# A change to a kernel

A Trainium2 kernel in Tile. Each change is traced through the code before it is run; then its result is given, and at the end why.

## The inputs

From the reference program:

~~~python
D_MODEL = 1024
BATCH = 1
SEQ = 512
DEPTH = 2
CTX_LEN = 256
GRID_W = 64
EPS = 1e-6
N_MOD = 6
N_HEADS = 8
N_KV_HEADS = 2
GQA_GROUP = N_HEADS // N_KV_HEADS
HEAD_DIM = 64
WINDOW = 128
ATTN_BLOCK = 128
ATTN_W = N_HEADS * HEAD_DIM
KV_W = N_KV_HEADS * HEAD_DIM
ROPE_BASE = 10000.0
ROPE_FREQS = HEAD_DIM // 4
POOL_SIZES = (2, 4, 8, 16)
POOL_GROUP_W = 64
POOL_W = len(POOL_SIZES) * POOL_GROUP_W
SGU_CHUNK = 128
SGU_GROUPS = 4
SGU_W = 256
SGU_GROUP_W = SGU_W // SGU_GROUPS
N_BRANCH = 3
Q_OFF = 0
K_OFF = Q_OFF + ATTN_W
V_OFF = K_OFF + KV_W
POOL_OFF = V_OFF + KV_W
SGU_U_OFF = POOL_OFF + POOL_W
SGU_V_OFF = SGU_U_OFF + SGU_W
GATE_OFF = SGU_V_OFF + SGU_W
IN_W = GATE_OFF + N_BRANCH * D_MODEL
PEER_HEADS = 8
PEER_KEYS = 128
PEER_EXPERTS = PEER_KEYS * PEER_KEYS
PEER_KEY_DIM = 256
PEER_HALF = PEER_KEY_DIM // 2
PEER_TOPK = 16
PEER_BLOCK = 128
kernel_name = "hybrid_dit_window_attn_pool_sgu_peer"
_drawn_inputs = setup_inputs
def setup_inputs(seed: int = 0) -> dict:
    key = jax.random.key(seed)
    ks = jax.random.split(key, 24)
    nrm = jax.random.normal
    f32 = jnp.float32
    L, D = DEPTH, D_MODEL
    return {
        "x": nrm(ks[0], (BATCH, SEQ, D), f32),
        "c": nrm(ks[1], (BATCH, D), f32),
        "ctx": nrm(ks[2], (BATCH, CTX_LEN, D), f32),
        "c_ctx": nrm(ks[3], (D,), f32),
        "w_mod": nrm(ks[4], (L, D, N_MOD * D), f32) * (0.5 * D ** -0.5),
        "b_mod": 0.02 * nrm(ks[5], (L, N_MOD * D), f32),
        "g_mix": 1.0 + 0.02 * nrm(ks[6], (L, D), f32),
        "g_ffn": 1.0 + 0.02 * nrm(ks[7], (L, D), f32),
        "w_in": nrm(ks[8], (L, D, IN_W), f32) * D ** -0.5,
        "attn_sink": 0.5 * nrm(ks[9], (L, N_HEADS), f32),
        "pool_w": nrm(ks[10], (L, len(POOL_SIZES), POOL_GROUP_W, POOL_GROUP_W), f32) * POOL_GROUP_W ** -0.5,
        "pool_scale": 1.0 + 0.02 * nrm(ks[11], (L, POOL_W), f32),
        "sgu_w": nrm(ks[12], (L, SGU_GROUPS, SGU_CHUNK, SGU_CHUNK), f32) * SGU_CHUNK ** -0.5,
        "sgu_b": 1.0 + 0.02 * nrm(ks[13], (L, SGU_GROUPS, SGU_CHUNK), f32),
        "w_br_attn": nrm(ks[14], (L, ATTN_W, D), f32) * ATTN_W ** -0.5,
        "w_br_pool": nrm(ks[15], (L, POOL_W, D), f32) * POOL_W ** -0.5,
        "w_br_sgu": nrm(ks[16], (L, SGU_W, D), f32) * SGU_W ** -0.5,
        "w_out": nrm(ks[17], (L, D, D), f32) * D ** -0.5,
        "peer_wq": nrm(ks[18], (L, D, PEER_HEADS * PEER_KEY_DIM), f32) * D ** -0.5,
        "peer_subkeys": nrm(ks[19], (L, PEER_HEADS, 2, PEER_KEYS, PEER_HALF), f32) * PEER_HALF ** -0.5,
        "peer_u": nrm(ks[20], (L, PEER_EXPERTS, D), f32) * D ** -0.5,
        "peer_v": 0.5 * nrm(ks[21], (L, PEER_EXPERTS, D), f32),
        "g_final": 1.0 + 0.02 * nrm(ks[22], (D,), f32),
    }
def setup_inputs(seed=0):
    import zlib
    import numpy as np
    out = dict(_drawn_inputs(seed))
    spreads = {}
    factors = {'g_mix': 4.432,
     'g_ffn': 25.352,
     'attn_sink': 8.0,
     'pool_scale': 5.971,
     'sgu_b': 19.228,
     'g_final': 8.028}
    for name, (base, spread) in spreads.items():
        noise = np.random.default_rng([zlib.crc32(name.encode()), seed]).standard_normal(out[name].shape)
        drawn = base * np.exp(spread * noise) if base else spread * noise
        out[name] = jnp.asarray(drawn.astype(out[name].dtype))
    for name, factor in factors.items():
        out[name] = (out[name] * factor).astype(out[name].dtype)
    return out
~~~

## The kernel

This version passes the check below. Parts that the changes do not touch are left out, as marked.

~~~python
from contextlib import ExitStack
import numpy as np
import concourse.bass as bass
import concourse.tile as tile
from concourse import mybir
from concourse._compat import with_exitstack
F32 = mybir.dt.float32
F32R = mybir.dt.float32r
F16 = mybir.dt.float16
I32 = mybir.dt.int32
U32 = mybir.dt.uint32
AF = mybir.ActivationFunctionType
ALU = mybir.AluOpType
AX = mybir.AxisListType
PSUM = bass.MemoryType.PSUM
DRAM = bass.MemoryType.DRAM
P = 128
D = 1024
NCH = D // P
SEQ = 512
CTX = 256
DEPTH = 2
EPS = 1e-6
NEG = -1e30
FLOW = -3.0e38
NM = 48
NEXP = P * P
SHUF = [(i + 16) % 32 for i in range(32)]
SLOTS = 128
NCAND = 136
GT = 32
GI = 4
GATHERED = (0, 96)
BRANCHES = ((1, "wbrP", 2), (2, "wbrS", 2), (0, "wbrA", 4))
RESIDENT = (28, 36)
RAW = (3, 5)
VRAW = ((5, 2), (5, 3))
class Background:
    def __init__(self):
        self.jobs = []
        self.busy = False
        self.in_order = False
    def add(self, gen, rate):
        job = [gen, rate, 0.0]
        self.jobs.append(job)
        return job
    def step(self, job):
        self.busy = True
        if next(job[0], self) is self:
            self.jobs.remove(job)
        self.busy = False
    def tick(self):
        if self.busy:
            return
        for job in list(self.jobs):
            job[2] += job[1]
            while job[2] >= 1.0 and job in self.jobs:
                job[2] -= 1.0
                self.step(job)
    def drain(self, job):
        while job in self.jobs:
            self.step(job)
@with_exitstack
def tile_backbone(ctx: ExitStack, tc: tile.TileContext, A, out, dbg=None):
    nc = tc.nc
    pe, dve, act, pool, sp = nc.tensor, nc.vector, nc.scalar, nc.gpsimd, nc.sync
    cp = ctx.enter_context(tc.tile_pool(name="const", bufs=1))
    dr = ctx.enter_context(tc.tile_pool(name="scratch", bufs=1, space=DRAM))
    bg = Background()
    A["vf"] = A["v"].rearrange("l i j d -> (l i j) d")
    def const(name, shape, dt, src):
        t = cp.tile(shape, dt, name=name)
        sp.dma_start(t, src)
        return t
    ident = const("ident", [P, P], F32, A["k_ident"])
    identR = cp.tile([P, P], F32R, name="identR")
    dve.tensor_copy(identR, ident)
    mask = cp.tile([P, 384], F32R, name="mask")
    with tc.tile_pool(name="tmp", bufs=1) as tmp:
        mask32 = tmp.tile([P, 384], F32, name="mask32")
        sp.dma_start(mask32, A["k_mask"])
        dve.tensor_copy(mask, mask32)
    io2 = cp.tile([P, P, 2], F16, name="io2")
    pool.iota(io2, pattern=[[1, P], [0, 2]], base=0, channel_multiplier=0, allow_small_or_imprecise_dtypes=True)
    io8 = cp.tile([P, 16, 8], F16, name="io8")
    pool.iota(io8, pattern=[[1, 16], [0, 8]], base=0, channel_multiplier=0, allow_small_or_imprecise_dtypes=True)
    ones = cp.tile([P, P], F32, name="ones")
    dve.memset(ones, 1.0)
    xT = cp.tile([P, NCH, SEQ], F32, name="xT")
    kcz = cp.tile([P, 2, 2, CTX], F32R, name="kcz")
    dve.memset(kcz.rearrange("p a b t -> p (a b t)").bitcast(F32), 0.0)
    vc = cp.tile([P, 2, P], F32, name="vc")
    gains = const("gains", [P, 5, NCH], F32, A["gains"])
    mod = [cp.tile([P, 2, NM], F32, name=f"mod{l}") for l in range(DEPTH)]
    bm = const("bm", [P, DEPTH, NM], F32, A["bmod"])
    cD = dr.tile([P, NCH, CTX], F32, name="cD")
    ctx_right = ExitStack()
    def load_silu(pl):
        silu = pl.tile([P, 2, D], F32, name="silu", tag="silu", bufs=1)
        sp.dma_start(silu, bass.AP(tensor=A["cond"].tensor, offset=A["cond"].offset, ap=[[0, P], [1, 2 * D]]))
        act.activation(silu, silu, AF.Silu)
        return silu
    def mod_load(pl, l, o, bufs):
        w = pl.tile([P, D], F32, name="wm", tag="wm", bufs=bufs)
        sp.dma_start(w, A["wmodT"][l, o])
        return w
    def mod_col(pl, silu, l, o, w, cd):
        j = pl.tile([P, D], F32, name="mj", tag="mj", bufs=1)
        dve.tensor_tensor_reduce(out=j, in0=w, in1=silu[:, cd], op0=ALU.mult, op1=ALU.add, scale=1.0,
                                 scalar=bm[:, l, o:o + 1], accum_out=mod[l][:, cd, o:o + 1])
    def mod_finish(l, cd, part):
        m = mod[l][:, cd]
        if part == 1:
            dve.scalar_tensor_tensor(m[:, 8:16], m[:, 8:16], 1.0, gains[:, l], op0=ALU.add, op1=ALU.mult)
        else:
            dve.tensor_scalar(m[:, 16:24], m[:, 16:24], 0.5, None, op0=ALU.mult)
            dve.scalar_tensor_tensor(m[:, 32:40], m[:, 32:40], 1.0, gains[:, 2 + l], op0=ALU.add, op1=ALU.mult)
    def mods_pe(pl, ps, l, conds):
        for g in range(16):
            o = 16 + 2 * g
            w = pl.tile([P, NCH, 256], F32, name="wmn", tag="wmn", bufs=1)
            sp.dma_start(w, A["wmodN"][g])
            p = ps.tile([P, 256], F32, name="pmod", tag="mm")
            for c in range(NCH):
                pe.matmul(p[:2], conds[:, c], w[:, c], start=c == 0, stop=c == NCH - 1)
            r = pl.tile([2, 256], F32, name="rmod", tag="rmod", bufs=2)
            act.copy(r, p[:2])
            yield
            t = ps.tile([P, 2, 2], F32, name="tmod", tag="po", bufs=1)
            for k in range(2):
                pe.transpose(t[:, k], r[:, k * P:(k + 1) * P], ident[:2, :2])
            dve.tensor_tensor(mod[l][:, :, o:o + 2], t.rearrange("p k c -> p c k"),
                              bm[:, l:l + 1, o:o + 2].to_broadcast([P, 2, 2]), op=ALU.add)
            yield
        for cd in range(2):
            mod_finish(l, cd, 2)
    def mods_dve(pl, silu):
        for o in range(8, 16):
            mod_col(pl, silu, 0, o, mod_load(pl, 0, o, 5), 0)
            yield
        mod_finish(0, 0, 1)
        for o in range(NM):
            conds = (1, 0) if o < 16 else (0,)
            w = mod_load(pl, 1, o, 5)
            for cd in conds:
                mod_col(pl, silu, 1, o, w, cd)
                yield
            if o in (15, 47):
                for cd in conds:
                    mod_finish(1, cd, 1 if o == 15 else 2)
    turn = [0.0, 0.5]
    rawp = [None, 0, 0]
    def raw_pool(es, bufs, parts=2):
        rawp[:] = [es.enter_context(tc.tile_pool(name="wr", bufs=1)), bufs, parts]
    def sub_engine():
        turn[0] += turn[1]
        if turn[0] >= 1.0:
            turn[0] -= 1.0
            return dve
        return pool
    def load_split(src, n, own):
        raw = rawp[0].tile([P, n], F32, name="wraw", tag="wraw", bufs=rawp[1])
        sp.dma_start(raw, src)
        hp_, bufs = (own, 1) if own else (rawp[0], rawp[2])
        hi = hp_.tile([P, n], F32R, name="whi", tag="whi", bufs=bufs)
        lo = hp_.tile([P, n], F32R, name="wlo", tag="wlo", bufs=bufs)
        act.copy(hi, raw)
        sub_engine().tensor_tensor(lo, raw, hi.bitcast(F32), op=ALU.subtract)
        return hi, lo
    class Weights:
        def __init__(self, srcs, ahead=1, own=None):
            self.srcs = list(srcs)
            self.own = own
            self.ready = [load_split(*self.srcs.pop(0), own) for _ in range(ahead)]
        def take(self):
            if self.srcs:
                self.ready.append(load_split(*self.srcs.pop(0), self.own))
            got = self.ready.pop(0)
            bg.tick()
            return got
    def split(hi, lo, src):
        act.copy(hi, src)
        dve.tensor_tensor(lo, src, hi.bitcast(F32), op=ALU.subtract)
    def mm3(ps, wh, wl, xh, xl):
        n = len(wh)
        for i in range(n):
            pe.matmul(ps, wh[i], xh[i], start=i == 0, stop=False)
            pe.matmul(ps, wh[i], xl[i], start=False, stop=False)
        for i in range(n):
            pe.matmul(ps, wl[i], xh[i], start=False, stop=i == n - 1)
    def chunks(t, n=NCH, w=P):
        return [t[:, i * w:(i + 1) * w] for i in range(n)]
    def rsqrt(v, wk, n):
        r = wk.tile([P, n], F32, name="nr", tag="nr", bufs=2)
        t = wk.tile([P, n], F32, name="nt", tag="nt", bufs=2)
        dve.tensor_scalar(t.bitcast(I32), v.bitcast(I32), 1, None, op0=ALU.arith_shift_right)
        dve.tensor_scalar(r.bitcast(I32), t.bitcast(I32), -1.0, float(0x5F3759DF), op0=ALU.mult, op1=ALU.add)
        for _ in range(4):
            dve.scalar_tensor_tensor(t, r, -0.5, r, op0=ALU.mult, op1=ALU.mult)
            dve.tensor_tensor(t, t, v, op=ALU.mult)
            dve.scalar_tensor_tensor(r, t, 1.5, r, op0=ALU.add, op1=ALU.mult)
        return r
    def rstd_bc(x, T, wk, ps, nt):
        nb = T // P
        gram = ps.tile([P, nb, P], F32, name="ngram", tag="mm")
        v = wk.tile([P, nb], F32, name="nv", tag="nv", bufs=1)
        for c in range(NCH):
            for b in range(nb):
                s = x[c][:, b * P:(b + 1) * P]
                pe.matmul(gram[:, b], s, s, start=c == 0 and b == 0, stop=c == NCH - 1 and b == nb - 1)
        for b in range(nb):
            j = wk.tile([P, P], F32, name="nj", tag="nj", bufs=1)
            dve.tensor_tensor_reduce(out=j, in0=gram[:, b], in1=ident, op0=ALU.mult, op1=ALU.add, scale=1.0 / D,
                                     scalar=EPS, accum_out=v[:, b:b + 1])
        r = rsqrt(v, wk, nb)
        dg = wk.tile([P, nb, P], F32, name="ndg", tag="at", bufs=nt)
        for b in range(nb):
            dve.tensor_scalar(dg[:, b], ident, r[:, b:b + 1], None, op0=ALU.mult)
        bc = ps.tile([P, T], F32, name="nbc", tag="mm")
        pe.matmul(bc, ones, dg.rearrange("p b t -> p (b t)"), start=True, stop=True)
        return bc
    def modulate(x, T, m, base, hp, wk, ps, nt, into=None):
        bc = rstd_bc(x, T, wk, ps, nt)
        h = None
        if into is None:
            h = hp.tile([P, 2, NCH, T], F32R, name="h", tag="h", bufs=1)
            into = parts(h)
        for c in range(NCH):
            t = wk.tile([P, T], F32, name="nx", tag="at", bufs=nt)
            dve.scalar_tensor_tensor(t, x[c], m[:, base + 8 + c:base + 9 + c], bc, op0=ALU.mult, op1=ALU.mult)
            sh = m[:, base + c:base + c + 1]
            act.activation(into[0][c], t, AF.Identity, bias=sh)
            dve.scalar_tensor_tensor(into[1][c], t, sh, into[0][c].bitcast(F32), op0=ALU.add, op1=ALU.subtract)
        return h
    def parts(h):
        return [h[:, 0, c] for c in range(NCH)], [h[:, 1, c] for c in range(NCH)]
    def proj(ps, ws, hh, hl, T):
        wh, wl = ws.take()
        p = ps.tile([P, T], F32, name="pj", tag="mm")
        mm3(p, chunks(wh), chunks(wl), hh, hl)
        return p
    def zero_padded(kz, src):
        for k in range(2):
            r = slice(64 * k, 64 * k + 64)
            split(kz[r, k, 0], kz[r, k, 1], src[r])
    def values(ps, l, hh, hl, nb, vN, gv):
        nv = P if gv is None else 384
        pt = []
        for _ in range(nb // 2):
            pc = ps.tile([P, 1024], F32, name="pvv", tag="pc", bufs=2)
            pt += [pc[:, :nv], pc[:, 512:512 + nv]]
        for c2 in range(NCH // 2):
            cc = slice(2 * c2, 2 * c2 + 2)
            raw = rawp[0].tile([P, 2, nv], F32, name="wvr", tag="wraw", bufs=rawp[1])
            sp.dma_start(raw, A["wvs"][l][:, cc, :nv])
            wh = rawp[0].tile([P, 2, nv], F32R, name="wvh", tag="whi", bufs=rawp[2])
            wl = rawp[0].tile([P, 2, nv], F32R, name="wvl", tag="wlo", bufs=rawp[2])
            split(wh, wl, raw)
            for k in range(2):
                c = 2 * c2 + k
                for b in range(nb):
                    s = slice(b * P, (b + 1) * P)
                    pe.matmul(pt[b], hh[c][:, s], wh[:, k], start=c == 0, stop=False)
                    pe.matmul(pt[b], hl[c][:, s], wh[:, k], start=False, stop=False)
                    pe.matmul(pt[b], hh[c][:, s], wl[:, k], start=False, stop=c == NCH - 1)
        for b in range(nb):
            act.copy(vN[:, b], pt[b][:, :P])
            if gv is not None:
                act.activation(gv[:, b], pt[b][:, P:], AF.Gelu_apprx_tanh)
    def ctx_keys_values(l, x, pl, ps, nt):
        into = [pl.tile([P, NCH, CTX], F32R, name="hc", tag=tg) for tg in ("yp", "yF")]
        hh, hl = [[t[:, c] for c in range(NCH)] for t in into]
        modulate(x, CTX, mod[l][:, 1], 0, None, pl, ps, nt, into=(hh, hl))
        kc = pl.tile([P, CTX], F32, name="kc", tag="rs", bufs=2)
        act.copy(kc, proj(ps, Weights([(A["winT"][l, 0], D)]), hh, hl, CTX))
        zero_padded(kcz, kc)
        values(ps, l, hh, hl, 2, vc, None)
    def mixer(l, x, lat, start=None, clear=None, before_attention=None, after_attention=None, finish=None):
        T = SEQ if lat else CTX
        nb = T // P
        m = mod[l][:, 0 if lat else 1]
        with ExitStack() as es:
            raw_pool(es, 3, 2 if lat else 3)
            pl = es.enter_context(tc.tile_pool(name="mx", bufs=1))
            ps = es.enter_context(tc.tile_pool(name="mps", bufs=3, space=PSUM))
            NAT = 4
            h = modulate([x[:, c] for c in range(NCH)], T, m, 0, pl, pl, ps, NAT)
            hh, hl = parts(h)
            if start is not None:
                start(pl, ps)
            def wbr(br, wn, nk):
                return [s_ for o in range(NCH) for s_ in ((A["winT"][l, 9 + br * NCH + o], D), (A[wn][l, o], nk * P))]
            ws = Weights([(A["winT"][l, o], D) for o in (7, 8, 5, 6)] + wbr(*BRANCHES[0]) + [(A["winT"][l, 0], D)]
                         + [s_ for g in range(4) for s_ in [(A["winT"][l, 1 + g], D)] + wbr(*BRANCHES[1])[4 * g:4 * g + 4]]
                         + wbr(*BRANCHES[2])
                         + [(A["wout"][l, o], D) for o in range(NCH)])
            vN = pl.tile([P, nb, P], F32, name="vN") if lat else vc
            uv = pl.tile([P, 2, 2 * T], F32, name="uv", tag="yF")
# ... lines 299 to 301 left out
            for i in range(2):
                act.activation(u[:, i], proj(ps, ws, hh, hl, T), AF.Gelu_apprx_tanh)
            vs = pl.tile([P, nb], F32, name="vs")
            for b in range(nb):
                j = pl.tile([P, 256], F32, name="vj", tag="rs", bufs=2)
# ... lines 307 to 312 left out
            sw = pl.tile([P, 4, P], F32, name="sw")
            sp.dma_start(sw, A["sguT"][l])
            sb = pl.tile([P, 2, P], F32, name="sb")
            for i in range(2):
                for k in range(2):
                    sp.dma_start(sb[64 * k:64 * k + 64, i], bass.AP(
                        tensor=A["sgub"].tensor, offset=A["sgub"].offset + (l * 4 + 2 * i + k) * P, ap=[[0, 64], [1, P]]))
            ys = pl.tile([P, 2, 2, T], F32R, name="ys", tag="ys")
            for i in range(2):
                p = ps.tile([P, nb, P], F32, name="pm", tag="mm")
                for b in range(nb):
                    for k in range(2):
                        g = 2 * i + k
                        pe.matmul(p[64 * k:64 * k + 64, b], gv[:, b, 64 * g:64 * g + 64], sw[:, g], start=True, stop=True)
                t = pl.tile([P, T], F32, name="yt", tag="tt", bufs=3)
                dve.tensor_tensor(t.rearrange("p (b q) -> p b q", b=nb), p, sb[:, i:i + 1].to_broadcast([P, nb, P]), op=ALU.add)
                dve.tensor_tensor(t, t, u[:, i], op=ALU.mult)
                split(ys[:, 0, i], ys[:, 1, i], t)
            pw = pl.tile([P, 2, P], F32, name="pw")
            dve.memset(pw, 0.0)
            for i in range(2):
                for k in range(2):
                    sp.dma_start(pw[64 * k:64 * k + 64, i, 64 * k:64 * k + 64], A["poolw"][l, 2 * i + k])
            psc = pl.tile([P, 2], F32, name="psc")
            sp.dma_start(psc, A["pscale"][l])
            yp = pl.tile([P, 2, 2, T], F32R, name="yp", tag="yp")
            W = T + 16
            for i in range(2):
                z = pl.tile([P, W], F32, name="z", tag="at", bufs=NAT)
                pool.memset(z[:, :8], 0.0)
                pool.memset(z[:, 8 + T:], 0.0)
                act.copy(z[:, 8:8 + T], proj(ps, ws, hh, hl, T))
                inv = pl.tile([P, T], F32, name="inv", tag="rs", bufs=2)
                sp.dma_start(inv, A["k_invl" if lat else "k_invc"][:, i])
                prev, s = z, 1
                for lev in range(2 * i + 2):
                    nxt = pl.tile([P, W], F32, name="zw", tag="at", bufs=NAT)
# ... lines 350 to 359 left out
                        pool.memset(nxt[part, W - q:W], 0.0)
                        pool.tensor_tensor(nxt[part, q:W - q], prev[part, 0:W - 2 * q], prev[part, 2 * q:W], op=ALU.add)
                    prev, s = nxt, 2 * s
                d = pl.tile([P, T], F32, name="pd", tag="tt", bufs=3)
                pool.tensor_tensor(d, prev[:, 8:8 + T], inv, op=ALU.mult)
                pool.tensor_tensor(d, d, z[:, 8:8 + T], op=ALU.subtract)
                p = ps.tile([P, T], F32, name="pp", tag="mm")
                pe.matmul(p, pw[:, i], d, start=True, stop=True)
                t = pl.tile([P, T], F32, name="pt", tag="tt", bufs=3)
                act.mul(t, p, psc[:, i:i + 1])
                split(yp[:, 0, i], yp[:, 1, i], t)
            mg = pl.tile([P, NCH, T], F32, name="mg", tag="mg", bufs=1)
            def branch(br, wn, nk):
                if br == 0:
                    yh = pl.tile([P, 4, T], F32R, name="yh", tag="yp")
                    yl = pl.tile([P, 4, T], F32R, name="yl", tag="ys")
                    for k in range(4):
                        split(yh[:, k], yl[:, k], yF[:, k])
                    y = [yh[:, k] for k in range(4)], [yl[:, k] for k in range(4)]
                else:
                    yy = yp if br == 1 else ys
                    y = [yy[:, 0, k] for k in range(2)], [yy[:, 1, k] for k in range(2)]
                for o in range(NCH):
                    pg = proj(ps, ws, hh, hl, T)
                    th = pl.tile([P, T], F32, name="th", tag="tt", bufs=3)
                    act.activation(th, pg, AF.Tanh, scale=0.5)
                    wh, wl = ws.take()
                    pb = ps.tile([P, T], F32, name="pb", tag="mm")
                    mm3(pb, chunks(wh, nk), chunks(wl, nk), *y)
                    if br == 1:
                        dve.scalar_tensor_tensor(mg[:, o], th, 1.0, pb, op0=ALU.add, op1=ALU.mult)
                    else:
                        t = pl.tile([P, T], F32, name="mt", tag="tt", bufs=3)
                        dve.scalar_tensor_tensor(t, th, 1.0, pb, op0=ALU.add, op1=ALU.mult)
                        pool.tensor_tensor(mg[:, o], mg[:, o], t, op=ALU.add)
                    yield
            def whole(steps):
                for _ in steps:
                    pass
            whole(branch(*BRANCHES[0]))
            second = branch(*BRANCHES[1])
            if clear is not None:
                clear()
            at = es.enter_context(tc.tile_pool(name="att", bufs=1))
            if lat:
                cos = at.tile([P, T], F32, name="cos")
                sp.dma_start(cos, A["k_cos"])
                sin = at.tile([P, T], F32, name="sin")
                sp.dma_start(sin, A["k_sin"])
            def rope(t):
                s = pl.tile([P, T], F32, name="rs", tag="rs", bufs=2)
                dve.stream_shuffle(s, t, SHUF)
                pool.tensor_tensor(s, s, sin, op=ALU.mult)
                dve.tensor_tensor(t, t, cos, op=ALU.mult)
                dve.tensor_tensor(t, t, s, op=ALU.add)
            kT = at.tile([P, T], F32, name="kT", tag="qT", bufs=2)
            act.copy(kT, proj(ps, ws, hh, hl, T))
            if lat:
                rope(kT)
                kz = at.tile([P, 2, 2, T], F32R, name="kz")
                dve.memset(kz.rearrange("p a b t -> p (a b t)").bitcast(F32), 0.0)
                zero_padded(kz, kT)
            else:
                zero_padded(kcz, kT)
            if before_attention is not None:
                before_attention(pl, at, ps, NAT)
            sk = at.tile([P, 8], F32, name="sk")
            sp.dma_start(sk, bass.AP(tensor=A["sink"].tensor, offset=A["sink"].offset + l * 8, ap=[[0, P], [1, 8]]))
            nsk = at.tile([P, 8], F32, name="nsk")
            dve.tensor_scalar(nsk, sk, -1.0, None, op0=ALU.mult)
            yF = pl.tile([P, 4, T], F32, name="yF", tag="yF")
            for g in range(4):
                q = at.tile([P, T], F32, name="qT", tag="qT", bufs=2)
                act.mul(q, proj(ps, ws, hh, hl, T), 0.125)
                if lat:
                    rope(q)
                qs2 = at.tile([P, 2, T], F32R, name="qs2", tag="qs2", bufs=2)
                split(qs2[:, 0], qs2[:, 1], q)
                po = ps.tile([P, T], F32, name="po", tag="po", bufs=1)
                for b in range(nb):
                    if (g * nb + b) % (nb // 2) == 0:
                        next(second)
                    qs = slice(b * P, (b + 1) * P)
                    b0, b1 = (max(b - 1, 0), min(b + 2, nb)) if lat else (0, 0)
                    nw = (b1 - b0) * P
                    mo = (b0 - b + 1) * P
                    segs = [(vN, j, (j - b0) * P) for j in range(b0, b1)] + [(vc, j, nw + j * P) for j in range(2)]
                    pr = []
                    for kv in range(2):
                        hd = 4 * kv + g
                        s = pl.tile([P, nw + CTX], F32, name="s", tag="at", bufs=NAT)
                        st = at.tile([P, 4], F32, name="st", tag="st", bufs=6)
                        pc = ps.tile([P, 1024], F32, name="pc", tag="pc", bufs=2)
                        def scores(o, kz_, last):
                            pe.matmul(o, qs2[:, 0, qs], kz_[:, 0], start=True, stop=False)
                            pe.matmul(o, qs2[:, 0, qs], kz_[:, 1], start=False, stop=False)
                            pe.matmul(o, qs2[:, 1, qs], kz_[:, 0], start=False, stop=last)
                        if lat:
                            pw_ = pc[:, 512 - nw:512]
                            scores(pw_, kz[:, kv, :, b0 * P:b1 * P], False)
                            pe.matmul(pw_, identR, mask[:, mo:mo + nw], start=False, stop=True)
                        scores(pc[:, 512:512 + CTX], kcz[:, kv], True)
                        sc = pc[:, 512 - nw:512 + CTX]
                        dve.tensor_reduce(st[:, 0:1], sc, axis=AX.X, op=ALU.max, negate=True)
                        dve.tensor_tensor(st[:, 0:1], st[:, 0:1], nsk[:, hd:hd + 1], op=ALU.min)
                        act.activation(s, sc, AF.Exp, bias=st[:, 0:1], accum_out=st[:, 1:2])
                        act.activation(st[:, 2:3], sk[:, hd:hd + 1], AF.Exp, bias=st[:, 0:1])
                        dve.tensor_tensor(st[:, 1:2], st[:, 1:2], st[:, 2:3], op=ALU.add)
                        dve.reciprocal(st[:, 1:2], st[:, 1:2])
                        dg = at.tile([P, P], F32, name="dg", tag="dg", bufs=4)
                        dve.tensor_scalar(dg, ident, st[:, 1:2], None, op0=ALU.mult)
                        pr.append((s, dg))
                    for n0 in range(0, len(segs), 2):
                        sg = segs[n0:n0 + 2]
                        pt = ps.tile([P, 2, 2, P], F32, name="ptp", tag="mm")
# ... lines 475 to 478 left out
                        sT = pl.tile([P, 2, 2, P], F32, name="sT", tag="rs", bufs=2)
# ... lines 480 to 489 left out
            mr = pl.tile([P, 2, NCH, T], F32R, name="mr", tag="h")
# ... lines 491 to 493 left out
            for o in range(NCH):
                wh, wl = ws.take()
                p = ps.tile([P, T], F32, name="pw_", tag="mm")
# ... lines 497 to 500 left out
    def retrieval(pk, ps, l, h, T, R, sc, nsc, own=None):
        nb = T // P
        hh, hl = parts(h)
        R += [dict(sf=pk.tile([P, 2, 16, 8], F16, name=f"sf{b}"), ts=pk.tile([P, 16, 8], F32, name=f"ts{b}"),
                  tp=pk.tile([P, 16, 8], U32, name=f"tp{b}"), si=pk.tile([P, 2, 16, 8], U32, name=f"si{b}")) for b in range(nb)]
        ws = Weights([(A["wq"][l, n], D) for n in range(16)], 0, own)
        for hd in range(8):
            sbk = pk.tile([P, 2, P], F32, name="sbk", tag="sbk", bufs=2)
            sp.dma_start(sbk, A["subk"][l][:, 2 * hd:2 * hd + 2])
            sv = [pk.tile([P, 2, 16], F32, name="sv", tag=f"sv{b}", bufs=2) for b in range(nb)]
            for p_ in range(2):
                wh, wl = ws.take()
                pq = ps.tile([P, T], F32, name="pq", tag="mm")
                mm3(pq, chunks(wh), chunks(wl), hh, hl)
                q = pk.tile([P, T], F32, name="q", tag="q", bufs=2)
                act.copy(q, pq)
                s = ps.tile([P, nb, P], F32, name="sc", tag=sc, bufs=nsc)
                for b in range(nb):
                    pe.matmul(s[:, b], q[:, b * P:(b + 1) * P], sbk[:, p_], start=True, stop=True)
                for b in range(nb):
                    s2 = pk.tile([P, P], F32, name="s2", tag="s2", bufs=2)
                    si = R[b]["si"][:, p_, :, hd]
                    v = sv[b][:, p_]
                    dve.max(v[:, 0:8], s[:, b])
                    dve.max_index(si[:, 0:8], v[:, 0:8], s[:, b])
                    dve.match_replace(s2, in_to_replace=v[:, 0:8], in_values=s[:, b], imm_value=FLOW)
                    dve.max(v[:, 8:16], s2)
                    dve.max_index(si[:, 8:16], v[:, 8:16], s2)
                if p_ == 0:
                    yield
            for b in range(nb):
                cand = pk.tile([P, NCAND], F32, name="cand", tag="cand", bufs=2)
                v1, v2 = sv[b][:, 0], sv[b][:, 1]
                dve.tensor_tensor(cand[:, :P].rearrange("p (a b) -> p a b", a=8),
                                  v1[:, 0:8].unsqueeze(2).to_broadcast([P, 8, 16]),
                                  v2[:, None, :].to_broadcast([P, 8, 16]), op=ALU.add)
                dve.tensor_scalar(cand[:, P:], v1[:, 8:16], v2[:, 0:1], None, op0=ALU.add)
                c2 = pk.tile([P, NCAND], F32, name="c2", tag="c2", bufs=2)
                ts, tp = R[b]["ts"][:, :, hd], R[b]["tp"][:, :, hd]
                dve.max(ts[:, 0:8], cand)
                dve.max_index(tp[:, 0:8], ts[:, 0:8], cand)
                dve.match_replace(c2, in_to_replace=ts[:, 0:8], in_values=cand, imm_value=FLOW)
                dve.max(ts[:, 8:16], c2)
                dve.max_index(tp[:, 8:16], ts[:, 8:16], c2)
            yield
    def experts(pk, r, nk=16):
        def sm(name, dt=F32, bufs=1):
            return pk.tile([P, SLOTS], dt, name=name, tag=name, bufs=bufs)
# ... lines 549 to 561 left out
        for n, (pos, nm) in enumerate(((a_, "ri"), (b_, "rj"))):
            t = sm(nm)
            for k0 in range(0, 16, nk):
                ks = slice(k0, k0 + nk)
                oh = pk.tile([P, nk, 16, 8], F16, name="loh", tag="loh", bufs=1)
# ... lines 567 to 577 left out
        z = pk.tile([P, 8], F32, name="zz", tag="zz", bufs=2)
# ... lines 579 to 582 left out
    gp = ctx.enter_context(tc.tile_pool(name="gat", bufs=1))
    g4 = [None]
    NG4 = 4
    def gather_prepare(pk, ps, l, r, h, t0, n, slot, nk=16):
        ri, rj, e = experts(pk, r, nk)
        b = dict(n=n, t0=t0, hN=gp.tile([P, D], F32, name="hN", tag=f"hN{slot}"),
                 idx=gp.tile([P, SLOTS], I32, name="idx", tag=f"idx{slot}"),
                 gate=gp.tile([P, SLOTS], F32, name="gate", tag=f"gate{slot}"), dots=gp.tile([P, SLOTS], F32, name="dots", tag="dots"))
        f = pk.tile([P, SLOTS], F32, name="f", tag="hf", bufs=1)
# ... lines 592 to 594 left out
        for half in range(2):
            pt = ps.tile([P, 4, P], F32, name="ph", tag="mm")
# ... lines 597 to 602 left out
    def gather(blocks):
        def rows(table, b, s):
            g = g4[0].tile([P, D], F32, name="g4", tag="g4", bufs=NG4)[:b["n"]]
            pool.indirect_dma_start(out=g, out_offset=None, in_=A[table],
                                    in_offset=bass.IndirectOffsetOnAxis(ap=b["idx"][:b["n"], s:s + 1], axis=0))
            return g
        lag = NG4 - 2
        for b in blocks:
            hN, dots, gate = (b[k][:b["n"]] for k in ("hN", "dots", "gate"))
            for table in ("u", "vf"):
                got = [rows(table, b, s) for s in range(lag)]
                for s in range(SLOTS):
                    if s + lag < SLOTS:
                        got.append(rows(table, b, s + lag))
                    g = got.pop(0)
                    w = gate[:, s:s + 1]
                    if table == "u":
                        ins = dve.tensor_tensor_reduce(out=g, in0=g, in1=hN, op0=ALU.mult, op1=ALU.add, scale=1.0, scalar=0.0,
                                                 accum_out=dots[:, s:s + 1])
                    elif s == 0:
                        ins = dve.tensor_scalar(hN, g, w, None, op0=ALU.mult)
                    else:
                        ins = dve.scalar_tensor_tensor(hN, g, w, hN, op0=ALU.mult, op1=ALU.add)
                    if bg.in_order:
                        tc.keep_in_program_order(ins)
                    yield
                if table == "u":
                    act.activation(dots, dots, AF.Gelu_apprx_tanh)
                    dve.tensor_tensor(gate, dots, gate, op=ALU.mult)
    def gather_add(ps, tag, x, b, m):
        n, t0 = b["n"], b["t0"]
        for half in range(2):
            pt = ps.tile([P, 4, P], F32, name="ga", tag=tag)
            for k in range(4):
                pe.transpose(pt[:, k, :n], b["hN"][:n, (4 * half + k) * P:(4 * half + k + 1) * P], ident[:n, :n])
            for k in range(4):
                c = 4 * half + k
                xs = x[c][:, t0:t0 + n]
                dve.scalar_tensor_tensor(xs, pt[:, k, :n], m[:, 40 + c:41 + c], xs, op0=ALU.mult, op1=ALU.add)
    def peer(l, rates):
        n_g = GATHERED[l]
        T = SEQ - n_g
        x, m = xT, mod[l][:, 0]
        gd = dr.tile([T // GT, P // GI, P, GI, GT], F32, name=f"gd{l}")
        ad = dr.tile([P, P, T], F32, name=f"ad{l}")
# ... lines 648 to 650 left out
        def pace(r):
            for job in bg.jobs:
                job[1] = r
        pace(rates[0])
        kept = {}
        with ExitStack() as es:
            pl = es.enter_context(tc.tile_pool(name="px", bufs=1))
            ps = es.enter_context(tc.tile_pool(name="pps", bufs=3, space=PSUM))
            with tc.tile_pool(name="pn", bufs=1) as pn:
                h = modulate([x[:, c] for c in range(NCH)], SEQ, m, 24, pl, pn, ps, 4)
            hh, hl = ([a[:, n_g:] for a in hs] for hs in parts(h))
            cols = pl.tile([P, 4, SEQ], F16, name="cols")
            def activations(ws, a):
                wh, wl = ws.take()
                pa = ps.tile([P, T], F32, name="pa", tag="mm")
                mm3(pa, chunks(wh), chunks(wl), hh, hl)
                act.activation(a, pa, AF.Gelu_apprx_tanh)
            with tc.tile_pool(name="pk", bufs=1) as pk, tc.tile_pool(name="pu", bufs=1) as pu, ExitStack() as er:
                raw_pool(er, RAW[0], 3)
                ws = Weights([(A["uT"][l, i], D) for i in range(spilled)])
                def gates(b, res):
                    pt = ps.tile([P, 3, P], F32, name="ptr", tag="sc", bufs=3)
# ... lines 673 to 676 left out
                    gf = pk.tile([P, P], F32, name="gf", tag="lf", bufs=1)
# ... lines 678 to 681 left out
                    for t0 in range(max(b * P, n_g), (b + 1) * P, 8):
                        td = t0 - n_g
                        if td % GT == 0:
                            gs = pu.tile([P, P, GT], F32, name="gs", tag="gs", bufs=2)
                        def oh(nm):
                            return pu.tile([P, 4, P, 2], F16, name=nm, tag=nm, bufs=2)
                        def col(n):
                            return cols[:, n, t0:t0 + 8].rearrange("p (a b) -> p a b", b=2)[:, :, None, :].to_broadcast([P, 4, P, 2])
# ... lines 690 to 695 left out
                        for q in range(2):
                            pg = ps.tile([P, 4, P], F32, name="pg", tag="pg", bufs=2)
# ... lines 698 to 706 left out
                def front():
                    R = []
# ... lines 709 to 721 left out
                for i in range(spilled):
                    a = pu.tile([P, T], F32, name="a", tag="a", bufs=2)
                    activations(ws, a)
                    act.dma_start(ad[i], a)
                    if i == 40:
                        pace_ = [j for j in bg.jobs if j is not fj]
                        for j in pace_:
                            j[1] = rates[1]
                bg.drain(fj)
            ar = ctx_right.enter_context(tc.tile_pool(name=f"ar{l}", bufs=1, side="right"))
            with ExitStack() as er:
# ... lines 733 to 735 left out
                for i in range(spilled, P):
                    kept[i] = ar.tile([P, T], F32, name=f"a{i}")
                    activations(ws, kept[i])
        with tc.tile_pool(name="vx", bufs=2) as vx, tc.tile_pool(name="vps", bufs=1, space=PSUM) as ps, ExitStack() as er:
            raw_pool(er, *VRAW[l])
            pace(rates[3])
            acc = [ps.tile([P, T], F32, name=f"acc{c}") for c in range(NCH)]
# ... lines 743 to 745 left out
            def weighted(n):
                i = order[n]
                if n % GI == 0:
                    g[0] = vx.tile([P, T // GT, GI, GT], F32, name="g", tag="g")
                    sp.dma_start(g[0], gd[:, i // GI].rearrange("t p i s -> p t i s"))
                if i in kept:
                    a = kept[i]
                else:
                    a = vx.tile([P, T], F32, name="a2", tag="a2", bufs=3)
                    sp.dma_start(a, ad[i])
                w = vx.tile([P, T], F32, name="w", tag="w")
                dve.tensor_tensor(w.rearrange("p (t s) -> p t s", s=GT), a.rearrange("p (t s) -> p t s", s=GT),
                                  g[0][:, :, i % GI], op=ALU.mult)
                ah = vx.tile([P, T], F32R, name="ah", tag="ah", bufs=3)
                al = vx.tile([P, T], F32R, name="al", tag="al", bufs=3)
                split(ah, al, w)
                return ah, al
            ready = weighted(0)
            for n in range(P):
# ... lines 765 to 768 left out
                for c in range(NCH):
                    s = slice(c * P, (c + 1) * P)
                    pe.matmul(acc[c], wh[:, s], ah, start=n == 0, stop=False)
                    pe.matmul(acc[c], wh[:, s], al, start=False, stop=False)
                    pe.matmul(acc[c], wl[:, s], ah, start=False, stop=n == P - 1)
            for c in range(NCH):
                dve.scalar_tensor_tensor(x[:, c, n_g:], acc[c], m[:, 40 + c:41 + c], x[:, c, n_g:], op0=ALU.mult, op1=ALU.add)
            for job in own:
                bg.drain(job)
        ctx_right.close()
        if blocks:
            with tc.tile_pool(name="aps", bufs=2, space=PSUM) as ps:
                for b in blocks:
                    gather_add(ps, "mm", [x[:, c] for c in range(NCH)], b, m)
    cblocks = []
    right = ExitStack()
    hp = right.enter_context(tc.tile_pool(name="hc", bufs=1, side="right"))
    cx = ExitStack()
    cxp = cx.enter_context(tc.tile_pool(name="cx", bufs=1, side="right"))
    cT = cxp.tile([P, NCH, CTX], F32, name="cT")
    sp.dma_start(cT, A["ctxT"])
    with tc.tile_pool(name="m0", bufs=1) as m0:
        silu = load_silu(m0)
        for o in range(16):
            w = mod_load(m0, 0, o, 5)
# ... lines 794 to 796 left out
        mod_finish(0, 1, 1)
        sp.dma_start(xT, A["xT"])
        turn[1] = 0.2
        conds = m0.tile([P, NCH, 2], F32, name="conds")
        sp.dma_start(conds, A["condT"])
        act.activation(conds, conds, AF.Silu)
        mj = []
        def rest_of_mods(pl, ps):
            mj.append(bg.add(mods_pe(m0, ps, 0, conds), 0.7))
            mj.append(bg.add(mods_dve(m0, silu), 1.25))
        hc = []
        def context_norm(pl, ps, nt):
            for job in mj:
                bg.drain(job)
            sp.dma_start(cD, cT)
            hc.append(modulate([cT[:, c] for c in range(NCH)], CTX, mod[0][:, 1], 24, hp, pl, ps, nt))
        mixer(0, cT, False, start=rest_of_mods, finish=context_norm)
    cx.close()
    def context_experts(pk, ps):
        R = []
        yield from retrieval(pk, ps, 0, hc[0], CTX, R, "po", 1, pk)
        for b in range(2):
            cblocks.append(gather_prepare(pk, ps, 0, R[b], hc[0], b * P, P, b, 8)[1])
            yield
    jobs = []
    def find_experts(pl, ps):
        pk = right.enter_context(tc.tile_pool(name="pkc", bufs=1, side="right"))
        jobs.append(bg.add(context_experts(pk, ps), 1.5))
    def gather_experts():
        bg.drain(jobs.pop())
        right.close()
        g4[0] = ctx.enter_context(tc.tile_pool(name="g4", bufs=1, side="right"))
        jobs.append(bg.add(gather(cblocks), 0.8))
    def dump(k):
        if dbg is not None:
            sp.dma_start(dbg[f"x{k}"], xT)
    turn[1] = 0.4
    def faster():
        jobs[0][1] = 4.0
    mixer(0, xT, True, start=find_experts, clear=gather_experts, after_attention=faster)
    dump(1)
    with tc.manual_schedule(engines={mybir.EngineType.Pool}):
        peer(0, (2.0, 1.4, 1.4, 1.25))
    dump(2)
    def second_context(pl, at, ps, nt):
        bg.drain(jobs.pop())
        half = [at.tile([P, 4, CTX], F32, name=f"cT{k}", tag="qs2", bufs=2) for k in range(2)]
        for k in range(2):
            sp.dma_start(half[k], cD[:, 4 * k:4 * k + 4])
        xs = [half[c // 4][:, c % 4] for c in range(NCH)]
        for b in range(2):
            gather_add(ps, "mm", xs, cblocks[b], mod[0][:, 1])
        ctx_keys_values(1, xs, pl, ps, nt)
    jobs[0][1] = 3.5
    bg.in_order = True
    mixer(1, xT, True, before_attention=second_context)
    dump(3)
    with tc.manual_schedule(engines={mybir.EngineType.Pool}):
        peer(1, (0, 1.0, 1.1, 1.1))
    dump(4)
    with tc.tile_pool(name="fin", bufs=1) as pf, tc.tile_pool(name="fps", bufs=2, space=PSUM) as ps:
        bc = rstd_bc([xT[:, c] for c in range(NCH)], SEQ, pf, ps, 4)
        for c in range(NCH):
            o = pf.tile([P, SEQ], F32, name="o", tag="o", bufs=3)
            dve.scalar_tensor_tensor(o, xT[:, c], gains[:, 4, c:c + 1], bc, op0=ALU.mult, op1=ALU.mult)
            sp.dma_start(out[:, c], o)
def _layout(inputs):
    def a(n):
        return np.asarray(inputs[n])
    def cols(v):
        return v.reshape(-1, P).T
    def tiles(w):
        k, o = w.shape
        return w.reshape(k // P, P, o // P, P).transpose(2, 1, 0, 3).reshape(o // P, P, k)
    L = DEPTH
# ... lines 872 to 875 left out
    r = {
        "xT": a("x")[0].T.reshape(NCH, P, SEQ).transpose(1, 0, 2),
        "ctxT": a("ctx")[0].T.reshape(NCH, P, CTX).transpose(1, 0, 2),
        "cond": np.concatenate([a("c")[0], a("c_ctx")]),
        "condT": np.stack([a("c")[0], a("c_ctx")]).reshape(2, NCH, P).transpose(2, 1, 0),
# ... lines 881 to 890 left out
        "sgub": a("sgu_b"),
        "wbrA": np.stack([tiles(w[qperm]) for w in a("w_br_attn")]),
        "wbrP": np.stack([tiles(w) for w in a("w_br_pool")]),
        "wbrS": np.stack([tiles(w) for w in a("w_br_sgu")]),
        "wout": np.stack([tiles(w) for w in a("w_out")]),
        "wq": np.stack([tiles(w) for w in a("peer_wq")]),
# ... lines 897 to 902 left out
    t = np.arange(SEQ)
    inv = f(10000.0) ** (-np.arange(16, dtype=f) / f(16))
    ang = np.stack([(t // 64).astype(f)[:, None] * inv, (t % 64).astype(f)[:, None] * inv], 1)
    cos, sin = np.cos(ang).astype(f), np.sin(ang).astype(f)
    r["k_cos"] = np.tile(np.stack([cos, cos], 2).reshape(SEQ, 64).T, (2, 1))
    r["k_sin"] = np.tile(np.stack([-sin, sin], 2).reshape(SEQ, 64).T, (2, 1))
    qi, kj = np.arange(P)[:, None], np.arange(384)[None, :]
    r["k_mask"] = np.where(np.abs(kj - 128 - qi) <= 128, 0.0, NEG).astype(f)
    r["k_ident"] = np.eye(P, dtype=f)
    for n, T in (("k_invl", SEQ), ("k_invc", CTX)):
        t = np.arange(T)
        rows = [1.0 / (np.clip(t + s // 2, 0, T) - np.clip(t - s // 2, 0, T)) for s in (2, 4, 8, 16)]
        r[n] = np.repeat(np.stack(rows), 64, 0).reshape(2, P, T).transpose(1, 0, 2).astype(f)
    return {k: np.ascontiguousarray(v) for k, v in r.items()}
def kernel(**inputs):
    import concourse.bacc as _bacc
    from concourse.bass_utils import run_bass_kernel_spmd as _run
    arrays = {f"in_{k}_dram": v for k, v in _layout(inputs).items()}
    nc = _bacc.Bacc("TRN2", target_bir_lowering=False, num_devices=1)
    aps = {k[3:-5]: nc.dram_tensor(k, v.shape, mybir.dt.from_np(v.dtype), kind="ExternalInput").ap() for k, v in arrays.items()}
    out = nc.dram_tensor("out_0_dram", (P, NCH, SEQ), F32, kind="ExternalOutput").ap()
    with tile.TileContext(nc) as tc:
        tile_backbone(tc, aps, out)
    r = _run(nc, [arrays], core_ids=[0])
    o = np.asarray(r.results[0]["out_0_dram"])
    return np.ascontiguousarray(o.transpose(1, 0, 2).reshape(D, SEQ).T)[None]
~~~

## The check

Each version is built for the chip and then run in the instruction-level simulator with its race detector on. The run must end, and the outputs must be finite and agree with the reference within bounds. A version can fail by a data race, a semaphore race, a deadlock, NaN or inf, wrong values, a read of memory that it has not written, or a refusal by the build. The simulator fills memory that was never written with NaN and refuses most reads of bytes that still belong to an earlier tile. Tile gives a tile its slot at its first write; tiles of one tag take their slots in the order in which the code first writes them, while other ready work may be reordered; a deadlock over slots is found when the kernel is built. The race detector takes semaphore waits and drains, with what follows from them, as order. Queue order serves between TensorE's matmuls and transposes, except in the row-tile case below; on another engine it does not order a compute instruction's write after an earlier compute instruction's read, whatever the distance. It also counts as data races, when nothing orders them, two engines on one PSUM bank and 32-partition quadrant, reads included; two matmuls from different row tiles of one tiling mode into one bank and quadrant; and two Pool instructions in which different Q7 cores both read or both write the same 16 partitions, the cores being counted from each operand's start partition. A wait on an engine's compute instruction covers its earlier compute instructions. Most reads of SBUF or PSUM bytes last written under another tensor's name are refused, padding included.

## Change 1, to the kernel above

~~~diff
--- before.py
+++ after.py
@@ -31,7 +31,7 @@
 GT = 32
 GI = 4
 GATHERED = (0, 96)
-BRANCHES = ((1, "wbrP", 2), (2, "wbrS", 2), (0, "wbrA", 4))
+BRANCHES = ((2, "wbrS", 2), (1, "wbrP", 2), (0, "wbrA", 4))
 RESIDENT = (28, 36)
 RAW = (3, 5)
 VRAW = ((5, 2), (5, 3))
@@ -61,7 +61,7 @@
         while job in self.jobs:
             self.step(job)
 @with_exitstack
-def tile_backbone(ctx: ExitStack, tc: tile.TileContext, A, out, dbg=None):
+def tile_backbone(ctx: ExitStack, tc: tile.TileContext, A, out):
     nc = tc.nc
     pe, dve, act, pool, sp = nc.tensor, nc.vector, nc.scalar, nc.gpsimd, nc.sync
     cp = ctx.enter_context(tc.tile_pool(name="const", bufs=1))
@@ -268,21 +268,20 @@
             if gv is not None:
                 act.activation(gv[:, b], pt[b][:, P:], AF.Gelu_apprx_tanh)
     def ctx_keys_values(l, x, pl, ps, nt):
-        into = [pl.tile([P, NCH, CTX], F32R, name="hc", tag=tg) for tg in ("yp", "yF")]
+        into = [pl.tile([P, NCH, CTX], F32R, name="hc", tag=tg) for tg in ("ys", "yF")]
         hh, hl = [[t[:, c] for c in range(NCH)] for t in into]
         modulate(x, CTX, mod[l][:, 1], 0, None, pl, ps, nt, into=(hh, hl))
         kc = pl.tile([P, CTX], F32, name="kc", tag="rs", bufs=2)
         act.copy(kc, proj(ps, Weights([(A["winT"][l, 0], D)]), hh, hl, CTX))
         zero_padded(kcz, kc)
         values(ps, l, hh, hl, 2, vc, None)
-    def mixer(l, x, lat, start=None, clear=None, before_attention=None, after_attention=None, finish=None):
+    def mixer(l, x, lat, ps, start=None, clear=None, before_attention=None, after_attention=None, finish=None):
         T = SEQ if lat else CTX
         nb = T // P
         m = mod[l][:, 0 if lat else 1]
         with ExitStack() as es:
             raw_pool(es, 3, 2 if lat else 3)
             pl = es.enter_context(tc.tile_pool(name="mx", bufs=1))
-            ps = es.enter_context(tc.tile_pool(name="mps", bufs=3, space=PSUM))
             NAT = 4
             h = modulate([x[:, c] for c in range(NCH)], T, m, 0, pl, pl, ps, NAT)
             hh, hl = parts(h)
@@ -337,12 +336,13 @@
             sp.dma_start(psc, A["pscale"][l])
             yp = pl.tile([P, 2, 2, T], F32R, name="yp", tag="yp")
             W = T + 16
+            means = []
             for i in range(2):
                 z = pl.tile([P, W], F32, name="z", tag="at", bufs=NAT)
                 pool.memset(z[:, :8], 0.0)
                 pool.memset(z[:, 8 + T:], 0.0)
                 act.copy(z[:, 8:8 + T], proj(ps, ws, hh, hl, T))
-                inv = pl.tile([P, T], F32, name="inv", tag="rs", bufs=2)
+                inv = pl.tile([P, T], F32, name="inv", tag="tt", bufs=3)
                 sp.dma_start(inv, A["k_invl" if lat else "k_invc"][:, i])
                 prev, s = z, 1
                 for lev in range(2 * i + 2):
@@ -360,14 +360,10 @@
                         pool.memset(nxt[part, W - q:W], 0.0)
                         pool.tensor_tensor(nxt[part, q:W - q], prev[part, 0:W - 2 * q], prev[part, 2 * q:W], op=ALU.add)
                     prev, s = nxt, 2 * s
-                d = pl.tile([P, T], F32, name="pd", tag="tt", bufs=3)
+                d = pl.tile([P, T], F32, name="pd", tag="rs", bufs=2)
+                means.append(d)
                 pool.tensor_tensor(d, prev[:, 8:8 + T], inv, op=ALU.mult)
                 pool.tensor_tensor(d, d, z[:, 8:8 + T], op=ALU.subtract)
-                p = ps.tile([P, T], F32, name="pp", tag="mm")
-                pe.matmul(p, pw[:, i], d, start=True, stop=True)
-                t = pl.tile([P, T], F32, name="pt", tag="tt", bufs=3)
-                act.mul(t, p, psc[:, i:i + 1])
-                split(yp[:, 0, i], yp[:, 1, i], t)
             mg = pl.tile([P, NCH, T], F32, name="mg", tag="mg", bufs=1)
             def branch(br, wn, nk):
                 if br == 0:
@@ -386,7 +382,7 @@
                     wh, wl = ws.take()
                     pb = ps.tile([P, T], F32, name="pb", tag="mm")
                     mm3(pb, chunks(wh, nk), chunks(wl, nk), *y)
-                    if br == 1:
+                    if br == 2:
                         dve.scalar_tensor_tensor(mg[:, o], th, 1.0, pb, op0=ALU.add, op1=ALU.mult)
                     else:
                         t = pl.tile([P, T], F32, name="mt", tag="tt", bufs=3)
@@ -397,6 +393,12 @@
                 for _ in steps:
                     pass
             whole(branch(*BRANCHES[0]))
+            for i in range(2):
+                p = ps.tile([P, T], F32, name="pp", tag="mm")
+                pe.matmul(p, pw[:, i], means[i], start=True, stop=True)
+                t = pl.tile([P, T], F32, name="pt", tag="tt", bufs=3)
+                act.mul(t, p, psc[:, i:i + 1])
+                split(yp[:, 0, i], yp[:, 1, i], t)
             second = branch(*BRANCHES[1])
             if clear is not None:
                 clear()
@@ -787,6 +789,8 @@
     cxp = cx.enter_context(tc.tile_pool(name="cx", bufs=1, side="right"))
     cT = cxp.tile([P, NCH, CTX], F32, name="cT")
     sp.dma_start(cT, A["ctxT"])
+    eh = ExitStack()
+    mps = eh.enter_context(tc.tile_pool(name="mps", bufs=3, space=PSUM))
     with tc.tile_pool(name="m0", bufs=1) as m0:
         silu = load_silu(m0)
         for o in range(16):
@@ -804,14 +808,12 @@
         def rest_of_mods(pl, ps):
             mj.append(bg.add(mods_pe(m0, ps, 0, conds), 0.7))
             mj.append(bg.add(mods_dve(m0, silu), 1.25))
-        hc = []
-        def context_norm(pl, ps, nt):
+        def rest(pl, ps, nt):
             for job in mj:
                 bg.drain(job)
-            sp.dma_start(cD, cT)
-            hc.append(modulate([cT[:, c] for c in range(NCH)], CTX, mod[0][:, 1], 24, hp, pl, ps, nt))
-        mixer(0, cT, False, start=rest_of_mods, finish=context_norm)
-    cx.close()
+        mixer(0, cT, False, mps, start=rest_of_mods, finish=rest)
+    sp.dma_start(cD, cT)
+    hc = []
     def context_experts(pk, ps):
         R = []
         yield from retrieval(pk, ps, 0, hc[0], CTX, R, "po", 1, pk)
@@ -820,6 +822,8 @@
             yield
     jobs = []
     def find_experts(pl, ps):
+        hc.append(modulate([cT[:, c] for c in range(NCH)], CTX, mod[0][:, 1], 24, hp, pl, ps, 4))
+        cx.close()
         pk = right.enter_context(tc.tile_pool(name="pkc", bufs=1, side="right"))
         jobs.append(bg.add(context_experts(pk, ps), 1.5))
     def gather_experts():
@@ -827,17 +831,13 @@
         right.close()
         g4[0] = ctx.enter_context(tc.tile_pool(name="g4", bufs=1, side="right"))
         jobs.append(bg.add(gather(cblocks), 0.8))
-    def dump(k):
-        if dbg is not None:
-            sp.dma_start(dbg[f"x{k}"], xT)
     turn[1] = 0.4
     def faster():
         jobs[0][1] = 4.0
-    mixer(0, xT, True, start=find_experts, clear=gather_experts, after_attention=faster)
-    dump(1)
+    mixer(0, xT, True, mps, start=find_experts, clear=gather_experts, after_attention=faster)
+    eh.close()
     with tc.manual_schedule(engines={mybir.EngineType.Pool}):
         peer(0, (2.0, 1.4, 1.4, 1.25))
-    dump(2)
     def second_context(pl, at, ps, nt):
         bg.drain(jobs.pop())
         half = [at.tile([P, 4, CTX], F32, name=f"cT{k}", tag="qs2", bufs=2) for k in range(2)]
@@ -849,11 +849,10 @@
         ctx_keys_values(1, xs, pl, ps, nt)
     jobs[0][1] = 3.5
     bg.in_order = True
-    mixer(1, xT, True, before_attention=second_context)
-    dump(3)
+    with tc.tile_pool(name="mps", bufs=3, space=PSUM) as mps:
+        mixer(1, xT, True, mps, before_attention=second_context)
     with tc.manual_schedule(engines={mybir.EngineType.Pool}):
-        peer(1, (0, 1.0, 1.1, 1.1))
-    dump(4)
+        peer(1, (0, 1.0, 1.2, 1.2))
     with tc.tile_pool(name="fin", bufs=1) as pf, tc.tile_pool(name="fps", bufs=2, space=PSUM) as ps:
         bc = rstd_bc([xT[:, c] for c in range(NCH)], SEQ, pf, ps, 4)
         for c in range(NCH):
~~~

### Trace

**Step 1. Hunks in order.**
- `BRANCHES` swaps its first two entries: SGU (`br` 2, reads `ys`) runs first, pool (`br` 1, reads `yp`) is interleaved with attention. The `ws` source list follows.
- `dbg` and `dump` are removed.
- `ctx_keys_values`: the `hc` high half moves from tag `yp` to tag `ys`.
- `mixer` takes `ps` from the caller.
- `inv` moves to tag `tt` (3 slots) and `d` to tag `rs` (2 slots), kept in `means`.
- The `pp` matmul, `pt` and the split into `yp` move behind the first branch.
- The first write of `mg` now belongs to `br == 2`.
- PSUM pool `mps` opens before `m0` and serves both layer-0 mixers, closed by `eh.close()`.
- The `cD` store moves behind the context mixer. The context `modulate` and `cx.close()` move into `find_experts`.
- Layer 1 gets its own `mps`, and `peer(1)` gets rates 1.2.

**Step 2. Weight order.** The `ws` list is `(7, 8, 5, 6)`, then `wbr(*BRANCHES[0])`, `winT[l, 0]`, then per g one q weight plus 4 entries of `wbr(*BRANCHES[1])`. The takes are u twice, z twice, 16 in the first branch, `kT`, then per g one q and the `next(second)` calls. For nb = 4 these fire at b = 0 and 2; for nb = 2 at b = 0 and 1. That gives 2 steps and 4 takes per g, 8 steps in total. Both branches have nk = 2, and gate index `9 + br * NCH + o` follows `br` (25..32 first, then 17..24). The moved `pp` block takes no weight. List and consumption agree.

**Step 3. `mg`.** Does anything read `mg` before it is written? `whole(branch(2, ...))` writes `mg[:, o]` for o = 0..7 under `if br == 2`. Branches 1 and 0 add through `mt` afterwards. The sum of three terms changes only in rounding order.

**Step 4. `yp`.** It is written by `split(yp[:, 0, i], yp[:, 1, i], t)` for i = 0, 1 before `second` is even created, and first read at the first `next(second)`. `pw` and `psc` have their own names in `pl` and stay live. Engines and operand memories of the moved lines are unchanged: PE from SBUF `means[i]`, ACT from PSUM `p`.

**Step 5. Tag `rs`, 2 slots.** Write order: `vj` tiles, d0, d1, then rope `rs`, `kc`, `sT`. Both slots are held by `means` through the first branch. Does anything in that window want `rs`? The branch takes slots of `tt`, `mm`, `mg`, `wraw`, `whi` and `wlo`. The background jobs use `m0` or `pk` tiles and the PSUM tags `mm` and `po`. The two `pp` matmuls release d0 and d1 before `rope(kT)`, and they depend only on an `mm` slot, so the hold ends.

**Step 6. Tag `tt`, 3 slots.** Order: yt0, yt1, inv0, inv1, then th/(no `mt` for br 2) eight times, pt0, pt1, then th and mt per step. inv0 takes the third slot, inv1 waits for yt0, which the `ys` split frees. Each inv is freed by `pool.tensor_tensor(d, prev..., inv)`, which needs an `rs` slot that a `vj` has already left. At most th and mt are live together later. Shapes are all `[P, T]` fp32, so no slot grows.

**Step 7. Tags `ys`, `yp`, `yF` (1 slot each) in layer 1.** `before_attention` runs `ctx_keys_values` while `second` has not started. `yp` is now live until the last `next(second)`, which is the reason `hc` must leave that tag. `ys` has its last reader in the first branch, already traced whole, so `hc` on `ys` gets the slot. Size: 8·256·4 = 8192 B against 2·2·512·4 = 8192 B. `hc` on `yF` follows `uv`, whose printed reader `u[:, i]` is in the `ys` loop. In branch 0, `yh` takes `yp` after step 8 of `second` (g = 3, b = 2) and `yl` takes `ys` after `values` has read `hc`. The call of branch 0 sits in lines 480 to 489, which are left out. No cycle shows in the printed lines.

**Step 8. PSUM.** Tags in `mps`: `mm` 3 × 1 bank, `po` 1 bank, `pc` 2 × 4096 B = 4 banks, 8 banks in total. Sharing the pool over both layer-0 mixers sizes each tag to its maximum: `mm` and `po` are at most 512 fp32, one bank. No other PSUM pool opens between `eh.enter_context` and `eh.close()`. `peer(0)` opens `pps` after the close, and layer 1's `with` ends before `peer(1)`. The context-to-latent handover now goes through tag slots instead of a pool release; each new tile's first matmul has `start=True`, including `start=c == 0 and b == 0` in `rstd_bc`. The Trainium skill, "PSUM — Partial Sum Buffer", states that such a matmul clears the written-bits of the whole bank on the 32-partition quadrants it writes, in `rstd_bc` all of them, so blocks b = 1.. overwrite regardless of the earlier occupant.

**Step 9. Moved context `modulate`.** It reads `cT` after the context mixer's last update and `mod[0][:, 1]` columns 24..39, written by `mods_pe` and `mod_finish(l, cd, 2)`, both drained in `rest`. It runs with `wk = pl` of the latent mixer: `nv` `[P, 2]` after the latent `[P, 4]`, `nj`, `nr`, `nt`, and `at` with bufs 4, equal to `NAT`. In `rsqrt` the second call takes the second `nr` and `nt` slots. `h` goes to `hp`, a separate pool from `pl`, so the latent `h` keeps its slot. `hc[0]` exists before `bg.add(context_experts...)`. `bc` holds one `mm` slot during 8 chunks, with no `bg.tick()` inside.

**Step 10. Pool lifetimes.** Right side: `hc`, `cx` open; `cx.close()` precedes `pkc`; `right.close()` then closes `pkc` and `hc`. The order is last-in first-out on that side. `sp.dma_start(cD, cT)` is traced before `cx.close()`, so it is an accessor of `cT` that the release depends on, and `cD` is read much later in `second_context`. `cT` (8192 B per partition) now overlaps the start of the latent mixer, at a time when `pkc` and `att` are not open; `pkc` holds 2 × 4096 B of `whi`/`wlo` plus more, so it exceeds `cx` and the peak is later and unchanged. A full total cannot be formed from the printed lines.

**Step 11. Rates.** `peer(1)` rates only pace `gather` steps; `g4` keeps `lag = 2` of 4 slots. The use of `rates[2]` is left out. Leftover steps go through `bg.drain(job)`. The removed `dump` calls emitted nothing with `dbg=None`, so no wait leaves with them. The pool branch inside attention adds Pool adds on `mg[:, o]`, same start partition for all operands.

**Step 12. Weighing.** No certain fault was found. The riskiest new access is `hc` on tag `ys`, closed by `whole(branch(*BRANCHES[0]))` finishing every read of `ys` first; next is the double hold of `rs`, closed by the moved `pe.matmul(p, pw[:, i], means[i], ...)`. Residual risk lies in SBUF space with `cx` open longer and in a slot cycle under the new pacing. The version is expected to pass.

Verdict before the run: it passes the check (chance of passing: 77 in 100).

### Result

The version passed the check.

## Why change 1 passed

A near version deadlocked:

~~~text
DeadlockException: Deadlock detected!
Tile wvh_23839 (needed by I-23841, InstTensorCopy from kernel.py::182) is waiting for a slot of tag 'whi' of pool 'wr' (bufs=2); all of that tag's slots are held by whi_23641, whi_23802.
Tile wvr_23891 (needed by I-23892, InstDMACopy from kernel.py::255) is waiting for a slot of tag 'wraw' of pool 'wr' (bufs=3); all of that tag's slots are held by wvr_23837, wvr_23855, wvr_23873.
Tile hc_23722 (needed by I-23769, InstActivation from kernel.py::232) is waiting for a slot of tag 'yp' of pool 'mx' (bufs=1); all of that tag's slots are held by yp_23000.
[cut]
~~~

From that version to this one (the hunks that bear on the fault; 8 others are left out):

~~~diff
--- before.py
+++ after.py
@@ -269,5 +269,5 @@
                 act.activation(gv[:, b], pt[b][:, P:], AF.Gelu_apprx_tanh)
     def ctx_keys_values(l, x, pl, ps, nt):
-        into = [pl.tile([P, NCH, CTX], F32R, name="hc", tag=tg) for tg in ("yp", "yF")]
+        into = [pl.tile([P, NCH, CTX], F32R, name="hc", tag=tg) for tg in ("ys", "yF")]
         hh, hl = [[t[:, c] for c in range(NCH)] for t in into]
         modulate(x, CTX, mod[l][:, 1], 0, None, pl, ps, nt, into=(hh, hl))
~~~

The risk lay in `ctx_keys_values`, which layer 1 runs through `before_attention`, before the first `next(second)`. Its `hc` tiles borrow single-slot tags of pool `mx`. With the swapped `BRANCHES`, `second` is the pool branch, so `yp` stays live until the eighth `next(second)`. `ys` is last read inside `whole(branch(*BRANCHES[0]))`. The line `for tg in ("ys", "yF")` therefore takes a slot whose last reader is written earlier, of equal size (8·256·4 = 2·2·512·4 = 8192 B).

The near version kept `("yp", "yF")`. Its message has `hc_23722` waiting for tag `yp`, held by `yp_23000`. Releasing `yp` needs the `mm3` reads in `second`, whose weights need `whi` slots. Those tiles are written after `wvh_23839`, which waits on `whi` (bufs=2). The message does not name the holders' sources. Likely `whi_23802` is the `winT[l, 0]` weight in `ctx_keys_values`, whose matmuls read `hc`, and `whi_23641` is the weight that `ws` loaded ahead. The `wvh` tiles are also released only by matmuls that read `hc`, which closes the cycle.

In the original kernel `yp` was safe there because the pool branch ran first and whole. The build found this deadlock, so no program existed.

On a chip. No chip run of this version is shown, and a pass in the simulator leaves that open.

The trace in hindsight. Step 7 decided it, naming why `hc` must leave `yp`; its 8192 B and g = 3, b = 2 recount correctly.

Step 5 is false twice, without effect on `rs`. "Use `m0` or `pk` tiles": `retrieval` also takes `wraw` from pool `wr`, and `gather_prepare` and `gather` use `gp` and `g4`. "Depend only on an `mm` slot": the matmuls also wait for `pw` and `means[i]`. Step 3's change "in rounding order" does not occur: only the first two terms swap, and one addition gives the same result either way round. Step 11's Pool adds on `mg[:, o]` inside attention are not new: the SGU branch issued the same adds there before.

Steps 7 (branch 0 call), 8 (no other pool, every first matmul) and 11 (rates) rested partly on left-out lines; step 10's unchanged peak was a guess. The pass settles SBUF space and slot cycles for this build.

To carry over. When two branches swap order, list every tile that borrows a single-slot tag from a branch input, and check that the input's last reader is written before the borrower's first write.
